# A change to a kernel

A Trainium2 kernel in Tile. Each change is traced through the code before it is run; then its result is given, and at the end why.

## The inputs

From the reference program:

~~~python
D_MODEL = 1024
BATCH = 1
SEQ = 512
DEPTH = 1
MIX_WIDTH = D_MODEL
GLA_HEADS = 4
GLA_DV = MIX_WIDTH // 2 // GLA_HEADS
GLA_DK = GLA_DV // 2
GLA_GATE_RANK = 16
GLA_GATE_NORM = 16.0
GLA_CHUNK = 64
SWA_HEAD_DIM = 64
SWA_Q_HEADS = MIX_WIDTH // 2 // SWA_HEAD_DIM
SWA_KV_HEADS = 2
SWA_BLOCK = 128
SWA_WINDOW = 128
REL_BUCKETS = 32
REL_MAX_DIST = 128
D_FF = 4 * D_MODEL
NORM_EPS = 1e-6
COL_SIZES = (
    GLA_HEADS * GLA_DK,
    GLA_HEADS * GLA_DK,
    GLA_HEADS * GLA_DV,
    GLA_HEADS * GLA_DV,
    2 * GLA_GATE_RANK,
    SWA_Q_HEADS * SWA_HEAD_DIM,
    SWA_KV_HEADS * SWA_HEAD_DIM,
    SWA_KV_HEADS * SWA_HEAD_DIM,
)
IN_COLS = int(sum(COL_SIZES))
SPLITS = [int(s) for s in np.cumsum(COL_SIZES)[:-1]]
DEPTH_2 = 2
HEAD_DIM = 64
Q_HEADS = 8
KV_HEADS = 2
GROUP = Q_HEADS // KV_HEADS
ATTN_WIDTH = Q_HEADS * HEAD_DIM
KV_WIDTH = KV_HEADS * HEAD_DIM
WINDOW = 128
BLOCK = 128
POOL_WIDTH = D_MODEL - ATTN_WIDTH
POOL_WINDOWS = (2, 4, 8, 16)
CONV_K = 31
def setup_inputs(seed=0):
    out = dict(first_inputs(seed))
    for name, value in second_inputs(seed + 1).items():
        if name != "x":
            out[name + "_2"] = value
    return out
def setup_inputs(seed=0):
    import zlib
    import numpy as np
    out = dict(_drawn_inputs(seed))
    spreads = {}
    factors = {'gla_norm': 2.888,
     'swa_sink': 64.0,
     'norm_mix_post': 2.937,
     'norm_mlp_pre': 10.244,
     'norm_mlp_post': 13.203,
     'a_sinks_2': 24.874,
     'c_dw_b_2': 15.511,
     'c_ln_b_2': 48.02,
     'pre_norm_2': 2.671,
     'post_norm_2': 11.351,
     'b_pool_scale_2': 3.141,
     'c_ln_g_2': 18.327}
    for name, (base, spread) in spreads.items():
        noise = np.random.default_rng([zlib.crc32(name.encode()), seed]).standard_normal(out[name].shape)
        drawn = base * np.exp(spread * noise) if base else spread * noise
        out[name] = __import__('jax').numpy.asarray(drawn.astype(out[name].dtype))
    for name, factor in factors.items():
        out[name] = (out[name] * factor).astype(out[name].dtype)
    return out
~~~

## The kernel

This version passes the check below. Parts that the changes do not touch are left out, as marked.

~~~python
from contextlib import ExitStack, contextmanager, nullcontext
import concourse.bass as bass
import concourse.tile as tile
from concourse import mybir
from concourse._compat import with_exitstack
F32 = mybir.dt.float32
F32R = mybir.dt.float32r
U32 = mybir.dt.uint32
AF = mybir.ActivationFunctionType
ALU = mybir.AluOpType
AX = mybir.AxisListType
PSUM = bass.MemoryType.PSUM
DRAM = bass.MemoryType.DRAM
T = 512
D = 1024
EPS = 1e-6
PARTS = ((0, 256), (256, 256))
PE_BLOCK, N_PE = 7, 16
LN_STEPS = 2
EARLY = 4
FULL, HA, HB = (0, 512), (0, 256), (256, 256)
CONV_AFTER = {0: ((0, *FULL, 31),), 1: ((1, *FULL, 0),), 2: ((2, *FULL, 6),), 3: ((3, *FULL, 0),), 4: ((4, *FULL, 31),), 5: ((5, *FULL, 0),), 6: (), 7: ()}
CONV_A = ((6, *HA, 31), (7, *HA, 0))
CONV_B = ((6, *HB, 31), (7, *HB, 0))
DONE = (0,1,2,3,4,5,6,7)
LO = [(0, 0)] * 12
POOL_LO = (1, 3)
LO_MLP = [(0, 0), (1, 1)]
LO_EVEN = [(1, 1), (1, 1)]
TP, PR = 14, 3
PRIO = 1000
PRIO2 = 2500
PRIO0 = 1000
C_IDENT, C_MF, C_MB, C_EDGE, C_SCAN = 0, 128, 256, 384, 448
C_CONST = 960
C_ALIBI = 2048
PSUM_BANKS = {"acc": 2, "s": 2, "tp": 2, "o": 1, "m": 1}
class Net:
    def __init__(self, ctx, tc):
        self.tc, self.nc = tc, tc.nc
        p = lambda name, bufs, **kw: ctx.enter_context(tc.tile_pool(name=name, bufs=bufs, **kw))
        self.const = p("const", 1)
        self.big = p("big", 13)
        self.wp = p("wp", 3)
        self.whp = p("whp", 4)
        self.tp = p("tp", TP)
        self.sqp = p("sqp", 2)
        self.prp = p("prp", PR)
        self.small = p("small", 4)
        self.dram = p("dram", 1, space=DRAM)
        self.psp = {t: p("ps_" + t, n, space=PSUM) for t, n in PSUM_BANKS.items()}
    def b8(self, dt=F32, name="b8"):
        return self.big.tile([128, 4, T], dt, tag="b8", name=name)
    def t2(self, shape=(128, T), dt=F32, name="t2"):
        return self.tp.tile(list(shape), dt, tag="t2", name=name)
    def ps(self, tag, shape=(128, T), name=None):
        return self.psp[tag].tile(list(shape), F32, tag=tag, name=name or "ps_" + tag)
    def xbuf(self):
        return Act([self.b8(F32R, "xh0"), self.b8(F32R, "xh1")], [self.b8(F32R, "xl0"), self.b8(F32R, "xl1")])
    def warm(self, func, after):
        with self.tc.issue_after(after.ins):
            self.nc.scalar.activation(out=self.idle, in_=self.eps, func=func)
    def split_into(self, hi, lo, src):
        nc = self.nc
        nc.scalar.activation(out=hi, in_=src, func=AF.Copy)
        nc.vector.tensor_tensor(out=lo, in0=src, in1=hi.bitcast(F32), op=ALU.subtract)
    def unit(self, loads, width=256, paired=False, dst=None, lo_eng=None, prio=PRIO):
        nc = self.nc
        ctx = self.tc.high_priority(prio) if prio else nullcontext()
        with ctx:
            n = 1024 // width
            raw = self.wp.tile([128, n, width], F32, tag="w", name="w")
            for d, src in loads(raw):
                nc.sync.dma_start(out=d, in_=src)
            if dst is None:
                dst = [(self.whp.tile([128, n, width], F32R, tag="wh", name="wh"),
                        self.whp.tile([128, n, width], F32R, tag="wl", name="wl"))]
            n //= len(dst)
            for d, (hi, lo) in enumerate(dst):
                rw = raw[:, d * n:(d + 1) * n]
                if paired:
                    split = lambda t, f: [t.rearrange(f, v=2, j=2)[:, :, :, i, :] for i in range(2)]
                    rv = split(rw, "p k (v j d) -> p k v j d")
                    hv, lv = (split(t, "p k (j v d) -> p k v j d") for t in (hi, lo))
                else:
                    rv, hv, lv = [rw], [hi], [lo]
                for r, h, l in zip(rv, hv, lv):
                    nc.scalar.activation(out=h, in_=r, func=AF.Copy)
                    (lo_eng or nc.vector).tensor_tensor(out=l, in0=r, in1=h.bitcast(F32), op=ALU.subtract)
        return [(hi[:, k, :], lo[:, k, :]) for hi, lo in dst for k in range(n)]
    def slab(self, *args, **kw):
        return [u for us in self.slab_steps(*args, **kw) for u in us]
    def slab_steps(self, w, c0, r0=0, width=256, rows="n", cols="n", dst=(None, None), lo=(0, 0), prio=PRIO):
        for kh in range(2):
            a = r0 + kh * 512
            def loads(raw, kh=kh, a=a):
                if rows == f"m{kh}":
                    for kv in range(2):
                        yield raw[kv * 64:(kv + 1) * 64], w[
                            a + kv * 256:a + (kv + 1) * 256, c0:c0 + width
                        ].rearrange("(j d) c -> d j c", d=64)
                elif cols == "p":
                    for kv in range(2):
                        yield raw[:, :, kv * 128:(kv + 1) * 128], w[
                            a:a + 512, c0 + kv * 256:c0 + kv * 256 + 128
                        ].rearrange("(k p) c -> p k c", p=128)
                else:
                    yield raw, w[a:a + 512, c0:c0 + width].rearrange("(k p) c -> p k c", p=128)
            yield self.unit(loads, width, cols == "p", dst[kh], self.nc.gpsimd if lo[kh] else None, prio)
    def fm(self, us, i, x, t0=0, nt=T, width=128, tag="acc"):
        nc = self.nc
        ps = self.ps(tag, [width, nt])
        n = 0
        for k, (hi, lo) in enumerate(us):
            xh, xl = x.hi(k, t0, nt), x.lo(k, t0, nt)
            for a, b in ((hi, xh), (hi, xl), (lo, xh)):
                nc.tensor.matmul(out=ps, lhsT=a[:, i * width:(i + 1) * width], rhs=b, start=n == 0, stop=n == 23)
                n += 1
        return ps
    def tm(self, us, x, tb, width=256):
        nc = self.nc
        ps = self.ps("acc", [128, width])
        n = 0
        for k, (hi, lo) in enumerate(us):
            xh, xl = x.hi(k, tb * 128, 128), x.lo(k, tb * 128, 128)
            for a, b in ((xh, hi), (xh, lo), (xl, hi)):
                nc.tensor.matmul(out=ps, lhsT=a, rhs=b, start=n == 0, stop=n == 23)
                n += 1
        return ps
class Act:
    def __init__(self, h, l):
        self.h, self.l = h, l
    def hi(self, k, t0=0, nt=T):
        return self.h[k // 4][:, k % 4, t0:t0 + nt]
    def lo(self, k, t0=0, nt=T):
        return self.l[k // 4][:, k % 4, t0:t0 + nt]
class InOrder:
    def __init__(self, tc):
        self.tc, self.last = tc, {}
    @contextmanager
    def __call__(self):
        traced = self.tc.nc.cur_bb.bb.instructions
        n = len(traced)
        yield
        for ins in traced[n:]:
            if ins.engine not in (mybir.EngineType.DVE, mybir.EngineType.Activation):
                continue
            if ins.engine in self.last:
                self.tc.add_manual_dep(ins, self.last[ins.engine], mybir.DependencyInfo(
                    mybir.DependencyClass.NoSync, mybir.DependencyReason.DATA), reason="issue order")
            self.last[ins.engine] = ins.name
class Norm:
    def __init__(self, net, eng=None, tag="sq"):
        self.net, self.acc, self.seen = net, net.t2(name="nacc"), set()
        self.eng, self.tag = eng or net.nc.vector, tag
    def add(self, src, t0, nt):
        net, nc = self.net, self.net.nc
        acc = self.acc[:, t0:t0 + nt]
        first = [p for p in PARTS if t0 <= p[0] < t0 + nt and p not in self.seen]
        self.seen.update(first)
        if first:
            nc.scalar.activation(out=acc, in_=src, func=AF.Square)
        else:
            sq = net.sqp.tile([128, nt], F32, tag=self.tag, name="sq")
            nc.scalar.activation(out=sq, in_=src, func=AF.Square)
            self.eng.tensor_tensor(out=acc, in0=acc, in1=sq, op=ALU.add)
    def finish(self, t0, nt):
        st = colsum(self.net, [self.acc[:, t0:t0 + nt]], nt)
        return spread(self.net, rsqrt_cols(self.net, st, nt // 128, 1.0 / D), nt)
def colsum(net, srcs, nt, tag="m"):
    nc = net.nc
    n = nt // 128
    st = net.ps(tag, [128, n], name="st")
    for i in range(n):
        for j, src in enumerate(srcs):
            nc.tensor.matmul(out=st[:, i:i + 1], lhsT=src[:, i * 128:(i + 1) * 128], rhs=net.ones[:, 0:1],
                             start=j == 0, stop=j == len(srcs) - 1)
    return st
def rsqrt_cols(net, src, n, scale, tag="r"):
    nc = net.nc
    r = net.small.tile([128, n], F32, tag=f"{tag}{n}", name="r")
    for i, (d, s) in enumerate([(r[:, i:i + 1], s) for i, s in enumerate(src)] if isinstance(src, list) else [(r, src)]):
        net.last_root = nc.scalar.activation(out=d, in_=s, func=AF.Sqrt, scale=scale, bias=net.eps[:, 0:1])
    nc.vector.reciprocal(out=r, in_=r)
    return r
def spread(net, r, nt, tag="tp"):
    nc = net.nc
    rb = net.ps(tag, [128, nt], name="rb")
    for i in range(nt // 128):
        net.last = nc.tensor.matmul(out=rb[:, i * 128:(i + 1) * 128], lhsT=r[:, i:i + 1].to_broadcast([128, 128]),
                         rhs=net.ident, start=True, stop=True)
    return rb
def attention(net, q, kt, v, bias, sink, nsink, span, done):
    nc = net.nc
    def scores(n, kv):
        kb0, kb1 = max(0, n - 1), min(3, n + 1) if span == 3 else n
        off = (kb0 - (n - 1)) * 128
        w = (kb1 - kb0 + 1) * 128
        r = slice(kv * 64, kv * 64 + 64)
        nm, den, es = (net.small.tile([128, 4], F32, tag=t, name=t) for t in ("nm", "den", "es"))
        ls = []
        for j in range(4):
            s = net.ps("s", [128, w])
            nc.tensor.matmul(out=s, lhsT=q[r, j, n * 128:(n + 1) * 128], rhs=kt[r, kb0 * 128:kb0 * 128 + w],
                             start=True, stop=True)
            l = net.t2([128, w], name="l")
            hd = kv * 4 + j
            nc.vector.tensor_tensor_reduce(out=l, in0=s, in1=bias[kv][:, j, off:off + w], scale=-1.0,
                                           scalar=nsink[:, hd:hd + 1], op0=ALU.add, op1=ALU.min,
                                           accum_out=nm[:, j:j + 1])
            nc.scalar.activation(out=l, in_=l, func=AF.Exp, scale=-1.0, bias=nm[:, j:j + 1],
                                 accum_out=den[:, j:j + 1])
            ls.append(l)
        nc.vector.tensor_tensor(out=es, in0=nm, in1=sink[:, kv * 4:kv * 4 + 4], op=ALU.add)
        nc.scalar.activation(out=es, in_=es, func=AF.Exp)
        return ls, den, es, kb0, w
    def sums(n, kv, o, st):
        ls, den, es, kb0, w = st
        r = slice(kv * 64, kv * 64 + 64)
        nc.vector.tensor_tensor(out=den, in0=den, in1=es, op=ALU.add)
        nc.vector.reciprocal(out=den, in_=den)
        for j in range(4):
            nc.vector.tensor_scalar(out=ls[j], in0=ls[j], scalar1=den[:, j:j + 1], scalar2=None, op0=ALU.mult)
        for i in range(w // 128):
            tps = net.ps("tp", [128, 4, 128])
            for j in range(4):
                nc.tensor.transpose(tps[:, j, :], ls[j][:, i * 128:(i + 1) * 128], net.ident)
            pt = net.t2([128, 4, 128], name="pt")
            if i % 2:
                nc.vector.tensor_copy(out=pt, in_=tps)
            else:
                nc.scalar.activation(out=pt, in_=tps, func=AF.Copy)
            nc.tensor.matmul(out=o[r, :], lhsT=v[:, kb0 + i, r], rhs=pt.rearrange("p j q -> p (j q)"),
                             start=i == 0, stop=i == w // 128 - 1)
    units = [(n, kv) for n in range(4) for kv in range(2)]
    st = scores(*units[0])
    yield
    o = None
    for i, (n, kv) in enumerate(units):
        nxt = scores(*units[i + 1]) if i < 7 else None
        yield
        if kv == 0:
            o = net.ps("o")
        sums(n, kv, o, st)
        if kv == 1:
            done(n, o.rearrange("p (j q) -> p j q", j=4))
        yield
        st = nxt
class Side:
    def __init__(self):
        self.q = []
    def add(self, gen):
        self.q.append(gen)
    def step(self, n=1):
        while n > 0 and self.q:
            try:
                next(self.q[0])
                n -= 1
            except StopIteration:
                self.q.pop(0)
    def drain(self):
        self.step(1 << 30)
def weave(main, side, per):
    due = 0.0
    for step in main:
        step()
        due += per
        while due >= 1.0:
            next(side, None)
            due -= 1.0
    for _ in side:
        pass
@with_exitstack
def net_kernel(ctx: ExitStack, tc: tile.TileContext, a, consts, onehot, out):
    nc = tc.nc
    net = Net(ctx, tc)
    const, small = net.const, net.small
    sync, pool = nc.sync, nc.gpsimd
    al = slice(0, 128)
    cs = const.tile([128, C_CONST], F32, name="cs")
    x_t = [net.b8(name="x_t"), net.b8(name="x_t")]
    x_d = a["x"][0]
    xv = [x_t[tb // 2].rearrange("p a t -> p (a t)")[:, (tb % 2) * D:(tb % 2 + 1) * D] for tb in range(4)]
# ... lines 284 to 288 left out
    rows0 = net.t2([8, 128], name="rows0")
    sync.dma_start(out=cs[:, C_IDENT:C_IDENT + 128], in_=consts[:, C_IDENT:C_IDENT + 128])
    sync.dma_start(out=rows0, in_=names[0][1].rearrange("o (k p) -> (o k) p", p=128))
    w_in = a["w_in"][0]
    for tb in range(2):
        sync.dma_start(out=xv[tb], in_=x_d[tb * 128:(tb + 1) * 128, :])
    net.ident = cs[:, C_IDENT:C_IDENT + 128]
    mask_f = cs[:, C_MF:C_MF + 128].bitcast(U32).unsqueeze(1).to_broadcast([128, 4, 128])
    mask_b = cs[:, C_MB:C_MB + 128].bitcast(U32).unsqueeze(1).to_broadcast([128, 4, 128])
    scan_m = cs[:, C_SCAN:C_SCAN + T]
    edge = cs[:, C_EDGE:C_EDGE + 64].rearrange("p (g t) -> p g t", g=4)
    net.ones = const.tile([128, 2], F32, name="ones")
    nc.vector.memset(net.ones, 1.0)
    net.eps = const.tile([128, 1], F32, name="eps")
    nc.vector.memset(net.eps, EPS)
    net.idle = const.tile([128, 1], F32, name="idle")
    vec = const.tile([128, 96], F32, name="vec")
    col = {nm: i * 8 for i, (nm, _) in enumerate(names)}
    g = lambda nm, k: vec[:, col[nm] + k:col[nm] + k + 1]
    pscale = lambda k: vec[:, 80 + k:81 + k]
    gateb = lambda h: vec[:, 84 + h:85 + h]
    vps = net.ps("m", [128, 8], name="vps0")
    nc.tensor.transpose(vps, rows0, net.ident[0:8, 0:8])
    nc.vector.tensor_copy(out=vec[:, 0:8], in_=vps)
    bias_t = const.tile([128, 8 * 384], F32, name="bias_t")
    ss = const.tile([128, 4], F32, name="ss")
    X = net.xbuf()
    first = InOrder(tc)
    def turn(tbs, tags):
        xp = [net.ps(t, [128, 2, 256], name="xT") for t in tags]
        for i, tb in enumerate(tbs):
            for k in range(8):
                nc.tensor.transpose(xp[k // 2][:, k % 2, i * 128:(i + 1) * 128], xv[tb][:, k * 128:(k + 1) * 128],
                                    net.ident)
        return xp
    def halves(xp, j, t0):
        src, ks = xp[j], (2 * j, 2 * j + 1)
        for i, k in enumerate(ks):
            nc.scalar.activation(out=X.hi(k, t0, 256), in_=src[:, i, :], func=AF.Copy, scale=g("norm_mix_pre", k))
        for i, k in enumerate(ks):
            nc.vector.scalar_tensor_tensor(out=X.lo(k, t0, 256), in0=src[:, i, :], scalar=g("norm_mix_pre", k),
                                           in1=X.hi(k, t0, 256).bitcast(F32), op0=ALU.mult, op1=ALU.subtract)
    def squares(tb):
        nc.scalar.activation(out=bias_t[:, (tb % 3) * D:(tb % 3 + 1) * D], in_=xv[tb], func=AF.Square,
                             accum_out=ss[:, tb:tb + 1])
    with first():
        squares(0)
        squares(1)
    us_kv = net.slab(w_in, 2080, prio=0)
    rel = const.tile([33, 8], F32, name="rel")
    nc.vector.memset(rel, -1e30)
    sync.dma_start(out=rel[0:32, :], in_=a["rel_bias"])
    oh = net.t2([33, 512], name="oh")
    sync.dma_start(out=oh, in_=onehot)
    lps = net.ps("acc", [8, 512], name="lps")
    nc.tensor.matmul(out=lps, lhsT=rel, rhs=oh, start=True, stop=True)
    line = net.t2([8, 512], name="line")
    nc.vector.tensor_copy(out=line, in_=lps)
    line_d = net.dram.tile([8, 512], F32, name="line_d")
    pool.dma_start(out=line_d, in_=line)
    bias = [bias_t[:, kv * 1536:(kv + 1) * 1536].rearrange("p (j s) -> p j s", j=4) for kv in range(2)]
    for tb in range(2, 4):
        sync.dma_start(out=xv[tb], in_=x_d[tb * 128:(tb + 1) * 128, :])
    xp = turn((0, 1), ("tp", "tp", "o", "m"))
    for j in range(4):
        halves(xp, j, 0)
    xp = turn((2, 3), ("acc", "acc", "tp", "tp"))
    kv_ps = [net.fm(us_kv, i, X, 0, 256, tag="s") for i in range(2)]
    for j in range(4):
        halves(xp, j, 256)
    kv_ps += [net.fm(us_kv, i, X, 256, 256, tag=t) for i, t in enumerate(("o", "m"))]
    us_q = []
    for step in net.slab_steps(w_in, 1568, cols="p", prio=0):
        us_q += step
    squares(2)
    squares(3)
    ld = line_d[:]
    for kv in range(2):
        pool.dma_start(out=bias[kv], in_=bass.AP(ld.tensor, ld.offset + kv * 2048, [[1, 128], [512, 4], [1, 384]]))
    r0 = const.tile([128, 4], F32, name="r0")
    nc.scalar.activation(out=r0, in_=ss, func=AF.Sqrt, scale=1.0 / D, bias=net.eps[:, 0:1])
    nc.vector.reciprocal(out=r0, in_=r0)
    rbp = spread(net, r0, T)
    rb = net.t2(name="rb0")
    nc.scalar.activation(out=rb, in_=rbp, func=AF.Copy)
    rows = net.t2([88, 128], name="rows")
    for i, (nm, ap) in enumerate(names[1:]):
        pool.dma_start(out=rows[i * 8:(i + 1) * 8, :], in_=ap.rearrange("o (k p) -> (o k) p", p=128))
    pool.dma_start(out=rows[72:76, :], in_=a["b_pool_scale_2"][0:1, :].rearrange("o (k p) -> (o k) p", p=128))
    pool.dma_start(out=rows[76:80, 0:64], in_=a["b_gate_fwd"][0:1, :].rearrange("o (h p) -> (o h) p", p=64))
    pool.dma_start(out=rows[76:80, 64:128], in_=a["b_gate_bwd"][0:1, :].rearrange("o (h p) -> (o h) p", p=64))
    vps = net.ps("tp", [128, 80], name="vps")
    nc.tensor.transpose(vps, rows[0:80, :], net.ident[0:80, 0:80])
    nc.vector.tensor_copy(out=vec[:, 8:88], in_=vps)
    def sinks(ap, nm):
        s = const.tile([128, 8], F32, name=nm)
        pool.dma_start(out=s, in_=ap.to_broadcast([128, 8]))
        ns = const.tile([128, 8], F32, name=nm + "n")
        nc.vector.tensor_scalar(out=ns, in0=s, scalar1=-1.0, scalar2=None, op0=ALU.mult)
        return s, ns
    sink1, nsink1 = sinks(a["swa_sink"][0:1, :], "sk1")
    gnorm = const.tile([128, 128], F32, name="gnorm")
    pool.dma_start(out=gnorm, in_=a["gla_norm"][0:1, :].to_broadcast([128, 128]))
    taps = const.tile([128, 8, 32], F32, name="taps")
    wg = net.t2([32, 4, 128], name="wg")
    pool.memset(wg, 0.0)
    pool.dma_start(out=wg[0:16, :, 0:64], in_=a["w_gate_up_fwd"][0].rearrange("r (h d) -> r h d", h=4))
    last = pool.dma_start(out=wg[16:32, :, 64:128], in_=a["w_gate_up_bwd"][0].rearrange("r (h d) -> r h d", h=4))
    with tc.issue_after(last.ins):
        pool.dma_start(out=cs[:, 128:C_CONST], in_=consts[:, 128:C_CONST])
    def scaled(dst, ps, t0=0, nt=T, scale=None, mul=None):
        m = (mul if mul is not None else rb)[:, t0:t0 + nt]
        if scale is None:
            nc.vector.tensor_tensor(out=dst, in0=ps, in1=m, op=ALU.mult)
        else:
            nc.vector.scalar_tensor_tensor(out=dst, in0=ps, scalar=scale, in1=m, op0=ALU.mult, op1=ALU.mult)
    def v_tok(vt):
        vps = net.ps("tp", [128, 4, 128], name="vps")
        for tb in range(4):
            nc.tensor.transpose(vps[:, tb, :], vt[:, tb * 128:(tb + 1) * 128], net.ident)
        v = net.t2([128, 4, 128], name="vs")
        nc.scalar.activation(out=v, in_=vps, func=AF.Copy)
        return v
    kt, vt = net.t2(name="kt"), net.t2(name="vt")
    for i, ps in enumerate(kv_ps):
        t0 = i // 2 * 256
        scaled((kt, vt)[i % 2][:, t0:t0 + 256], ps, t0, 256)
    q = net.b8(name="q_s")
    back = lambda t: t.rearrange("p (n c) -> p n c", c=128)
    for sl in range(2):
        us = us_q if sl == 0 else net.slab(w_in, 1568 + 128, cols="p")
        for j in range(2):
            ps = net.fm(us, j, X)
            nc.vector.scalar_tensor_tensor(out=back(q[:, sl * 2 + j, :])[:, :, ::-1], in0=back(ps), scalar=0.125,
                                           in1=back(rb), op0=ALU.mult, op1=ALU.mult)
    v = v_tok(vt)
    M = net.xbuf()
    def done1(n, o):
        tt = slice(n * 128, n * 128 + 128)
        o = o[:, :, ::-1]
        nc.scalar.activation(out=M.h[1][:, :, tt], in_=o, func=AF.Copy)
        nc.vector.tensor_tensor(out=M.l[1][:, :, tt], in0=o, in1=M.h[1][:, :, tt].bitcast(F32), op=ALU.subtract)
    q_g, k_g, b_g = net.b8(name="q_g"), net.b8(name="k_g"), net.b8(name="b_g")
    dec = const.tile([128, 4, 8], F32, name="dec")
    def gates():
        with tc.high_priority(PRIO):
            zraw = net.wp.tile([128, 8, 32], F32, tag="w", name="zraw")
            sync.dma_start(out=zraw, in_=w_in[:, 1536:1568].rearrange("(k p) c -> p k c", p=128))
            zh = net.whp.tile([128, 8, 32], F32R, tag="wh", name="zh")
            zl = net.whp.tile([128, 8, 32], F32R, tag="wl", name="zl")
            net.split_into(zh, zl, zraw)
        zu = [(zh[:, k, :], zl[:, k, :]) for k in range(8)]
        z = net.t2([32, T], name="z")
        nc.vector.tensor_tensor(out=z, in0=net.fm(zu, 0, X, width=32), in1=rb[0:32, :], op=ALU.mult)
        es = []
        for h in range(4):
            gp = net.ps(("tp", "tp", "m", "o")[h], name="gp")
            nc.tensor.matmul(out=gp, lhsT=wg[:, h, :], rhs=z, start=True, stop=True)
            e = net.t2(name="e")
            nc.scalar.activation(out=e, in_=gp, func=AF.Abs, bias=gateb(h))
            nc.vector.tensor_scalar(out=b_g[:, h, :], in0=gp, scalar1=gateb(h), scalar2=0.0, op0=ALU.add, op1=ALU.min)
            es.append(e)
        for e in es:
            nc.scalar.activation(out=e, in_=e, func=AF.Exp, scale=-1.0)
        for e in es:
            nc.scalar.activation(out=e, in_=e, func=AF.Ln, bias=1.0)
        for h in range(4):
            b = b_g[:, h, :]
            nc.vector.tensor_tensor(out=es[h], in0=b, in1=es[h], op=ALU.subtract)
            for rr, st_ in ((slice(0, 64), 1), (slice(64, 128), -1)):
                nc.vector.tensor_tensor_scan(out=b[rr, ::st_], data0=scan_m[rr], data1=es[h][rr, ::st_], initial=0.0,
                                             op0=ALU.mult, op1=ALU.add)
    def qk(c0, dst, scale):
        us = []
        def block(j):
            if not us:
                us.extend(net.slab(w_in, c0))
            ps = net.fm(us, j, X)
            t = net.t2(name="qk")
            scaled(t, ps, scale=scale)
            for i in range(2):
                for o in range(2):
                    nc.scalar.activation(out=dst[o * 64:o * 64 + 64, 2 * j + i, :], in_=t[i * 64:i * 64 + 64, :],
                                         func=AF.Copy)
        return [lambda j=j: block(j) for j in range(2)]
    main = [gates] + qk(256, k_g, None) + qk(0, q_g, 0.125)
    weave(main, attention(net, q, kt, v, bias, sink1, nsink1, 3, done1), 3.4)
    va = net.b8(name="va")
    ga = net.b8(name="ga")
    o_g = net.b8(name="o_g")
    oss = const.tile([128, 16], F32, name="oss")
    am = [net.t2([128, 4, 128], name=f"am{d}") for d in range(2)]
    Sh = [net.t2([128, 4, 128], name=f"S{i}") for i in range(2)]
    S = lambda rr, c: Sh[c // 4][rr, c % 4, :]
    for t in am + Sh:
        pool.memset(t, 0.0)
    chunks = lambda t: t.rearrange("p (c t) -> p c t", c=8)
    def gla():
        hs = {}
        def decays(h):
            b = b_g[:, h, :]
            b3 = chunks(b)
            d_ = dec[:, h, :]
            nc.scalar.activation(out=d_[0:64, :], in_=b3[0:64, :, 63], func=AF.Exp, scale=1.0 / 16)
            nc.scalar.activation(out=d_[64:128, :], in_=b3[64:128, :, 0], func=AF.Exp, scale=1.0 / 16)
            ki, qd, ks = net.t2(name="ki"), net.t2(name="qd"), net.t2(name="ks")
            nc.scalar.activation(out=ki, in_=b, func=AF.Exp, scale=-1.0 / 16)
            nc.scalar.activation(out=qd, in_=b, func=AF.Exp, scale=1.0 / 16)
            nc.vector.tensor_tensor(out=ki, in0=ki, in1=k_g[:, h, :], op=ALU.mult)
            nc.vector.tensor_tensor(out=ks.rearrange("p (c t) -> p c t", c=8), in0=chunks(ki),
                                    in1=d_.unsqueeze(2).to_broadcast([128, 8, 64]), op=ALU.mult)
            nc.vector.tensor_tensor(out=qd, in0=qd, in1=q_g[:, h, :], op=ALU.mult)
            kps = net.ps("tp", [128, 4, 128], name="kps")
            for tb in range(4):
                nc.tensor.transpose(kps[:, tb, :], ks[:, tb * 128:(tb + 1) * 128], net.ident)
            kst = net.t2([128, 4, 128], name="kst")
            nc.scalar.activation(out=kst, in_=kps, func=AF.Copy)
            hs[h] = ki, qd, kst
        def states(h):
            ki, qd, kst = hs[h]
            d_ = dec[:, h, :]
            ds = []
            for hf in range(2):
                dp = net.ps("s", [128, 4, 128], name="dp")
                for i in range(4):
                    c = i * 2 + hf
                    rr = slice((c % 2) * 64, (c % 2) * 64 + 64)
                    nc.tensor.matmul(out=dp[:, i, :], lhsT=kst[rr, c // 2, :], rhs=va[rr, c // 2, h * 128:(h + 1) * 128],
                                     start=True, stop=True)
                ds.append(dp)
            for step in range(7):
                for lo_, c, d in ((0, step, 1), (64, 7 - step, -1)):
                    rr = slice(lo_, lo_ + 64)
                    src = ds[c % 2][rr, c // 2, :]
                    if step == 0:
                        nc.scalar.activation(out=S(rr, c + d), in_=src, func=AF.Copy)
                    else:
                        nc.vector.scalar_tensor_tensor(out=S(rr, c + d), in0=S(rr, c), scalar=d_[rr, c:c + 1],
                                                       in1=src, op0=ALU.mult, op1=ALU.add)
            for d, mask in enumerate((mask_f, mask_b)):
                rr = slice(d * 64, d * 64 + 64)
                ap_ = net.ps("tp", [128, 4, 128], name="ap")
                for tb in range(4):
                    tt = slice(tb * 128, tb * 128 + 128)
                    nc.tensor.matmul(out=ap_[:, tb, :], lhsT=ki[rr, tt], rhs=qd[rr, tt], start=True, stop=True)
                nc.vector.copy_predicated(out=am[d], mask=mask, data=ap_)
        def outs(h):
            ki, qd, kst = hs.pop(h)
            vh = lambda tb: va[:, tb, h * 128:(h + 1) * 128]
            op_ = net.ps("o", [128, 4, 128], name="op")
            for tb in range(4):
                nc.tensor.matmul(out=op_[:, tb, :], lhsT=am[0][:, tb, :], rhs=vh(tb), start=True, stop=False)
                nc.tensor.matmul(out=op_[:, tb, :], lhsT=am[1][:, tb, :], rhs=vh(tb), start=False, stop=False)
                for i in range(2):
                    c = tb * 2 + i
                    nc.tensor.matmul(out=op_[i * 64:i * 64 + 64, tb, :], lhsT=qd[:, c * 64:c * 64 + 64], rhs=S(al, c),
                                     start=False, stop=True)
            sq = net.t2([128, 4, 128], name="sqo")
            nc.scalar.activation(out=sq, in_=op_, func=AF.Square)
            nc.scalar.activation(out=o_g[:, h, :], in_=op_.rearrange("p a b -> p (a b)"), func=AF.Copy)
            nc.vector.tensor_reduce(out=oss[:, h * 4:h * 4 + 4], in_=sq, axis=AX.X, op=ALU.add)
        decays(0)
# ... lines 551 to 559 left out
    def tok(c0, dst, eng):
        us = []
        def block(tb):
            if not us:
                us.extend(net.slab(w_in, c0))
            ps = net.tm(us, X, tb)
            nc.scalar.activation(out=dst(tb), in_=ps, func=AF.Copy, scale=r0[:, tb:tb + 1])
        return [lambda tb=tb: block(tb) for tb in range(4)]
    cols = lambda t, i: lambda tb: t[:, tb, i * 256:(i + 1) * 256]
    gla_side = gla()
    for step in tok(512, cols(va, 0), 0):
        step()
    weave(tok(768, cols(va, 1), 0) + tok(1024, cols(ga, 0), 0) + tok(1280, cols(ga, 1), 0), gla_side, 1.1)
    for tb in range(4):
        gt = ga[:, tb, :]
        nc.scalar.activation(out=gt, in_=gt, func=AF.Silu)
        gv = gt.rearrange("p (h d) -> p h d", h=4)
        pool.tensor_tensor(out=gv, in0=gv, in1=gnorm.unsqueeze(1).to_broadcast([128, 4, 128]), op=ALU.mult)
    ro = rsqrt_cols(net, oss, 16, 1.0 / 128)
    for h in range(4):
        tp = net.ps("tp", name="otp")
        for tb in range(4):
            ov = o_g[:, h, tb * 128:(tb + 1) * 128]
            nc.vector.scalar_tensor_tensor(out=ov, in0=ov, scalar=ro[:, h * 4 + tb:h * 4 + tb + 1],
                                           in1=ga[:, tb, h * 128:(h + 1) * 128], op0=ALU.mult, op1=ALU.mult)
            nc.tensor.transpose(tp[:, tb * 128:(tb + 1) * 128], ov, net.ident)
        net.split_into(M.hi(h), M.lo(h), tp)
    H = [net.b8(name="h"), net.b8(name="h")]
    class Post:
        def __init__(self, gpost, gpre, scaled=False, folded=True):
            self.gpost, self.gpre, self.scaled, self.folded = gpost, gpre, scaled, folded
            self.order = InOrder(tc)
            self.y = [net.b8(name="y"), net.b8(name="y")]
            self.norm = self.X = self.rb = None
        def yb(self, k, t0, nt):
            return self.y[k // 4][:, k % 4, t0:t0 + nt]
        def sq(self, src, t0, nt):
            if self.norm is None:
                self.norm = Norm(net)
            self.norm.add(src, t0, nt)
        def take(self, k, ps, t0, nt):
            nc.scalar.activation(out=self.yb(k, t0, nt), in_=ps, func=AF.Copy, scale=g(self.gpost, k))
            self.sq(ps, t0, nt)
        def finish(self, t0, nt):
            if self.X is None:
                self.X = net.xbuf()
                if not self.scaled:
                    self.rb = net.t2(name="rbs")
            X, order = self.X, self.order
            pair = lambda t, j: t[j // 2][:, (j % 2) * 2:(j % 2) * 2 + 2, t0:t0 + nt]
            acc = net.t2([128, 2, nt], name="nacc2")
            rb = self.norm.finish(t0, nt)
            def scale_y(j):
                if self.folded:
                    nc.vector.tensor_tensor(out=pair(self.y, j), in0=pair(self.y, j),
                                            in1=rb.unsqueeze(1).to_broadcast([128, 2, nt]), op=ALU.mult)
                    return
                for k in (j * 2, j * 2 + 1):
                    y = self.yb(k, t0, nt)
                    nc.vector.scalar_tensor_tensor(out=y, in0=y, scalar=g(self.gpost, k), in1=rb, op0=ALU.mult,
                                                   op1=ALU.mult)
            def add_h(j, eng):
                eng.tensor_tensor(out=pair(H, j), in0=pair(self.y, j), in1=pair(H, j), op=ALU.add)
            def hi(j):
                for k in (j * 2, j * 2 + 1):
                    nc.scalar.activation(out=X.hi(k, t0, nt), in_=H[k // 4][:, k % 4, t0:t0 + nt], func=AF.Copy,
                                         scale=g(self.gpre, k))
            def lo(j):
                for k in (j * 2, j * 2 + 1):
                    nc.vector.scalar_tensor_tensor(out=X.lo(k, t0, nt), in0=H[k // 4][:, k % 4, t0:t0 + nt],
                                                   scalar=g(self.gpre, k), in1=X.hi(k, t0, nt).bitcast(F32),
                                                   op0=ALU.mult, op1=ALU.subtract)
            sqs = []
            sts = [net.ps(t, [128, 1], name="st") for t in ("s", "s")] if self.scaled else None
            def square(j):
                d = acc if not sqs else net.prp.tile([128, 2, nt], F32, tag="pr", name="sn")
                nc.scalar.activation(out=d, in_=pair(H, j), func=AF.Square)
                sqs.append(d)
            def gather(i):
                nc.vector.tensor_tensor(out=acc, in0=acc, in1=sqs[i], op=ALU.add)
            for j in (0, 2):
                with order():
                    scale_y(j + 1)
                    add_h(j + 1, pool)
                    scale_y(j)
                    add_h(j, nc.vector)
                    if not self.scaled:
                        hi(j)
                        hi(j + 1)
                    if j == 2 or self.scaled:
                        square(j)
                        square(j + 1)
                    if self.scaled:
                        for sq in sqs[-2:]:
                            for i in range(2):
# ... lines 655 to 696 left out
        us = {}
# ... lines 698 to 710 left out
    A, B = PARTS
    LATE = [(k, None) for k in range(4)] + [(k, p) for p in PARTS for k in range(4, 8)]
    BOTH = [(k, p) for h in range(2) for p in PARTS for k in range(h * 4, h * 4 + 4)]
    def blocks(slab_of, order, x, sink, split, per=3):
        us = {}
        def get(s):
            if s not in us:
                us[s] = slab_of(s)
            return us[s]
        for t0, nt in PARTS if split else ():
# ... lines 721 to 726 left out
    def residual():
        for k in range(8):
            xk = net.t2([128, 4, 128], name="xk")
            sync.dma_start(out=xk, in_=x_d[:, k * 128:(k + 1) * 128].rearrange("(b p) c -> p b c", p=128))
            ps = net.ps("s", name="xT2")
            for tb in range(4):
                nc.tensor.transpose(ps[:, tb * 128:(tb + 1) * 128], xk[:, tb, :], net.ident)
            nc.scalar.activation(out=H[k // 4][:, k % 4, :], in_=ps, func=AF.Copy)
            yield
# ... lines 736 to 739 left out
    X, rb = post.X, post.rb
    w_up, w_down = a["w_up"][0], a["w_down"][0]
    post = Post("norm_mlp_post", "pre0", folded=False)
    for gi in range(4):
        F = net.xbuf()
        def relu2(k, ps, t0, nt):
            v_ = net.t2([128, nt], name="v_")
            nc.vector.scalar_tensor_tensor(out=v_, in0=ps, scalar=0.0, in1=rb[:, t0:t0 + nt], op0=ALU.max, op1=ALU.mult)
            nc.scalar.activation(out=F.hi(k, t0, nt), in_=v_, func=AF.Square)
            pool.tensor_tensor(out=v_, in0=v_, in1=v_, op=ALU.mult)
            nc.vector.tensor_tensor(out=F.lo(k, t0, nt), in0=v_, in1=F.hi(k, t0, nt).bitcast(F32), op=ALU.subtract)
# ... lines 751 to 764 left out
            def take(k, ps, t0, nt):
                y = post.yb(k, t0, nt)
                nc.vector.tensor_tensor(out=y, in0=y, in1=ps, op=ALU.add)
                post.sq(y, t0, nt)
            post.take = take
            out_gemm(lambda s: net.slab(w_down, s * 256, r0=gi * 1024), F, post, LATE)
    X, rb = post.X, post.rb
# ... lines 772 to 780 left out
        tps = net.ps("tp", [128, 4, 32], name="tps")
# ... lines 782 to 786 left out
    kt, vt = net.t2(name="kt"), net.t2(name="vt")
    def put_a(tag, ps, t0, nt):
        if tag[0] == "g":
            sg = sga[:, tag[1], t0:t0 + nt]
            scaled(sg, ps, t0, nt)
            nc.scalar.activation(out=sg, in_=sg, func=AF.Silu)
        elif tag[0] == "q":
            scaled(q[:, tag[1], t0:t0 + nt], ps, t0, nt, scale=0.125)
        else:
            scaled({"k": kt, "v": vt}[tag[0]][:, t0:t0 + nt], ps, t0, nt)
    def slab_a(s):
        return net.slab(wa, (768, 896, 512, 0, 128)[s], cols="n" if s == 2 else "p", lo=LO_EVEN[s] if s < 2 else (0, 0))
# ... lines 799 to 803 left out
    M = net.xbuf()
    def done2(n, o):
        tt = slice(n * 128, n * 128 + 128)
        y = net.t2([128, 4, 128], name="ya")
        nc.vector.tensor_tensor(out=y, in0=o, in1=sga[:, :, tt], op=ALU.mult)
        nc.scalar.activation(out=M.h[0][:, :, tt], in_=y, func=AF.Copy)
        nc.vector.tensor_tensor(out=M.l[0][:, :, tt], in0=y, in1=M.h[0][:, :, tt].bitcast(F32), op=ALU.subtract)
# ... lines 811 to 825 left out
    def gb_block(us, gq):
        if not us:
            us.extend(net.slab(wa, 1792 + (gq // 2) * 256))
        scaled(sgb[:, gq, :], net.fm(us, gq % 2, X))
    main = []
# ... lines 831 to 837 left out
        last = nc.scalar.activation(out=sg, in_=sg, func=AF.Silu)
# ... lines 839 to 850 left out
    X = post.X
    wc = a["c_w_in_2"][0]
    mean_w = const.tile([128, 128], F32, name="mean_w")
    nc.vector.memset(mean_w, 1.0 / D)
    mhalf = const.tile([128, 2], F32, name="mhalf")
# ... lines 856 to 859 left out
    def tap_range(k, t0, nt):
        lo_of = lambda s: max(s - t0, 0)
        src = lambda s: blk(gl, k)[:, t0 + lo_of(s) - s:t0 + nt - s]
        return lambda s: taps[:, k, 30 - s:31 - s], lo_of, src
    def conv_pe(k):
        _, z, src = tap_range(k, 0, T)
        cp = net.ps("o", name="cp")
        for s in range(N_PE):
            nc.tensor.matmul(out=cp[:, z(s):T], lhsT=diag[:, s], rhs=src(s), start=s == 0, stop=s == N_PE - 1)
        return cp
    queue = {}
    def note(key, ins):
        queue.setdefault(key, []).append(ins.ins)
        return ins
    def behind(*keys):
        st = ExitStack()
        for key in keys:
            for ins in queue.get(key, [])[-2:]:
                st.enter_context(tc.issue_after(ins))
        return st
    def conv(k, t0, nt, n_pool, cp=None):
# ... lines 881 to 883 left out
        for s in range(n_dve, 31):
# ... lines 885 to 892 left out
            pr = net.prp.tile([128, nt], F32, tag="pr", name="pr")
# ... lines 894 to 897 left out
        def add(s, out):
            return nc.vector.scalar_tensor_tensor(out=out, in0=src(s), scalar=tap(s), in1=cp[:, z(s):nt], op0=ALU.mult,
                                           op1=ALU.add)
# ... lines 901 to 917 left out
    def glu(usa, usb, i, k, parts):
        for t0, nt in parts:
            dst = blk(gl, k)[:, t0:t0 + nt]
            pb = net.fm(usb, i, X, t0, nt)
            pa = net.fm(usa, i, X, t0, nt)
            with tc.high_priority(PRIO):
                nc.scalar.activation(out=dst, in_=pb, func=AF.Sigmoid)
                nc.vector.tensor_tensor(out=dst, in0=pa, in1=dst, op=ALU.mult)
            side.step(5)
# ... lines 927 to 943 left out
        us = net.slab(wc, 2048 + s * 256, lo=LO[8 + s], prio=PRIO2)
# ... lines 945 to 949 left out
    wl = a["c_w_out_2"][0]
# ... lines 951 to 953 left out
    def wide(hf, u):
        if not hf:
            dst = None
        elif u < 2:
            dst = [(w8[:, u * 2 + d:u * 2 + d + 1], w2()) for d in range(2)]
        else:
            dst = [(w2(), w2()) for d in range(2)]
        ws[hf] += net.unit(lambda raw: [(raw, wl[u * 256:u * 256 + 256, hf * T:hf * T + T].rearrange(
            "(k p) c -> p k c", p=128))], T, dst=dst, prio=0)
# ... lines 963 to 968 left out
    Y = net.xbuf()
    def layer_norm(t0, nt):
        tt = slice(t0, t0 + nt)
# ... lines 972 to 978 left out
        for j in range(4):
# ... lines 980 to 982 left out
            sq = net.sqp.tile([128, 2, nt], F32, tag="sq", name="sn")
# ... lines 984 to 989 left out
        r = small.tile([128, nt // 128], F32, tag="rln", name="rln")
# ... lines 991 to 1006 left out
    ssq = const.tile([128, 4, 2], F32, name="ssq")
    def products(ps, tb, hf, k):
        xh, xl = Y.hi(k, tb * 128, 128), Y.lo(k, tb * 128, 128)
        hi, lo = ws[hf][k]
        for n, (a_, b_) in enumerate(((xh, hi), (xh, lo), (xl, hi))):
            nc.tensor.matmul(out=ps, lhsT=a_, rhs=b_, start=k == 0 and n == 0, stop=k == 7 and n == 2)
    def evict(ps, tb, hf):
        nc.vector.tensor_tensor(out=zt(tb)[:, hf * T:(hf + 1) * T], in0=ps, in1=gpost[:, hf * T:(hf + 1) * T], op=ALU.mult)
        sq = net.sqp.tile([128, T], F32, tag="sq", name="sq")
        nc.scalar.activation(out=sq, in_=ps, func=AF.Square, accum_out=ssq[:, tb, hf:hf + 1])
    def residual_out(tb):
        st = small.tile([128, 1], F32, tag="st1", name="st1")
        nc.vector.tensor_tensor(out=st, in0=ssq[:, tb, 0:1], in1=ssq[:, tb, 1:2], op=ALU.add)
        r = rsqrt_cols(net, st, 1, 1.0 / D)
        for hf in range(2):
            hT = net.ps("s", name="hT")
            for k in range(4):
                nc.tensor.transpose(hT[:, k * 128:(k + 1) * 128], H[hf][:, k, tb * 128:(tb + 1) * 128], net.ident)
            zv = zt(tb)[:, hf * T:(hf + 1) * T]
            nc.vector.scalar_tensor_tensor(out=zv, in0=zv, scalar=r[:, 0:1], in1=hT, op0=ALU.mult, op1=ALU.add)
            sync.dma_start(out=out[0, tb * 128:(tb + 1) * 128, hf * T:(hf + 1) * T], in_=zv)
# ... lines 1028 to 1053 left out
            ps = net.ps("acc", name="acc8")
# ... lines 1055 to 1058 left out
_INS = [
# ... lines 1060 to 1070 left out
    same = (p[:, None] // 64) == (p[None, :] // 64)
# ... lines 1072 to 1093 left out
def kernel(**inputs):
# ... lines 1095 to 1101 left out
    def put(name, arr):
        arr = _np.ascontiguousarray(arr)
        arrays[f"in_{name}_dram"] = arr
        return nc.dram_tensor(f"in_{name}_dram", arr.shape, _mybir.dt.from_np(arr.dtype), kind="ExternalInput").ap()
# ... lines 1106 to 1108 left out
    consts, onehot = put("shape_constants", c), put("shape_onehot", oh)
    out = nc.dram_tensor("out_0_dram", (1, T, D), _mybir.dt.float32, kind="ExternalOutput").ap()
# ... lines 1111 to 1115 left out
~~~

## The check

Each version is built for the chip and then run in the instruction-level simulator with its race detector on. The run must end, and the outputs must be finite and agree with the reference within bounds. A version can fail by a data race, a semaphore race, a deadlock, NaN or inf, wrong values, a read of memory that it has not written, or a refusal by the build. The simulator fills memory that was never written with NaN and refuses most reads of bytes that still belong to an earlier tile. Tile gives a tile its slot at its first write; tiles of one tag take their slots in the order in which the code first writes them, while other ready work may be reordered; a deadlock over slots is found when the kernel is built.

## Change 1, to the kernel above

~~~diff
--- before.py
+++ after.py
@@ -29,6 +29,7 @@
 LO_EVEN = [(1, 1), (1, 1)]
 TP, PR = 14, 3
 PRIO = 1000
+WV1 = 4.2
 PRIO2 = 2500
 PRIO0 = 1000
 C_IDENT, C_MF, C_MB, C_EDGE, C_SCAN = 0, 128, 256, 384, 448
@@ -357,6 +358,24 @@
     for j in range(4):
         halves(xp, j, 256)
     kv_ps += [net.fm(us_kv, i, X, 256, 256, tag=t) for i, t in enumerate(("o", "m"))]
+    wg = net.t2([32, 4, 128], name="wg")
+    rowg = net.t2([8, 128], name="rowg")
+    pool.memset(wg, 0.0)
+    pool.dma_start(out=rowg[0:4, :], in_=a["b_pool_scale_2"][0:1, :].rearrange("o (k p) -> (o k) p", p=128))
+    for i, nm in enumerate(("fwd", "bwd")):
+        pool.dma_start(out=rowg[4:8, i * 64:i * 64 + 64], in_=a["b_gate_" + nm][0:1, :].rearrange("o (h p) -> (o h) p", p=64))
+        pool.dma_start(out=wg[i * 16:i * 16 + 16, :, i * 64:i * 64 + 64],
+                       in_=a["w_gate_up_" + nm][0].rearrange("r (h d) -> r h d", h=4))
+    pool.dma_start(out=cs[:, 128:C_CONST], in_=consts[:, 128:C_CONST])
+    vps = net.ps("acc", [128, 8], name="vpsg")
+    nc.tensor.transpose(vps, rowg, net.ident[0:8, 0:8])
+    nc.vector.tensor_copy(out=vec[:, 80:88], in_=vps)
+    with nullcontext():
+        zraw = net.wp.tile([128, 8, 32], F32, tag="w", name="zraw")
+        sync.dma_start(out=zraw, in_=w_in[:, 1536:1568].rearrange("(k p) c -> p k c", p=128))
+        zh = net.whp.tile([128, 8, 32], F32R, tag="wh", name="zh")
+        zl = net.whp.tile([128, 8, 32], F32R, tag="wl", name="zl")
+        net.split_into(zh, zl, zraw)
     us_q = []
     for step in net.slab_steps(w_in, 1568, cols="p", prio=0):
         us_q += step
@@ -371,15 +390,12 @@
     rbp = spread(net, r0, T)
     rb = net.t2(name="rb0")
     nc.scalar.activation(out=rb, in_=rbp, func=AF.Copy)
-    rows = net.t2([88, 128], name="rows")
+    rows = net.t2([72, 128], name="rows")
     for i, (nm, ap) in enumerate(names[1:]):
         pool.dma_start(out=rows[i * 8:(i + 1) * 8, :], in_=ap.rearrange("o (k p) -> (o k) p", p=128))
-    pool.dma_start(out=rows[72:76, :], in_=a["b_pool_scale_2"][0:1, :].rearrange("o (k p) -> (o k) p", p=128))
-    pool.dma_start(out=rows[76:80, 0:64], in_=a["b_gate_fwd"][0:1, :].rearrange("o (h p) -> (o h) p", p=64))
-    pool.dma_start(out=rows[76:80, 64:128], in_=a["b_gate_bwd"][0:1, :].rearrange("o (h p) -> (o h) p", p=64))
-    vps = net.ps("tp", [128, 80], name="vps")
-    nc.tensor.transpose(vps, rows[0:80, :], net.ident[0:80, 0:80])
-    nc.vector.tensor_copy(out=vec[:, 8:88], in_=vps)
+    vps = net.ps("tp", [128, 72], name="vps")
+    nc.tensor.transpose(vps, rows, net.ident[0:72, 0:72])
+    nc.vector.tensor_copy(out=vec[:, 8:80], in_=vps)
     def sinks(ap, nm):
         s = const.tile([128, 8], F32, name=nm)
         pool.dma_start(out=s, in_=ap.to_broadcast([128, 8]))
@@ -390,12 +406,6 @@
     gnorm = const.tile([128, 128], F32, name="gnorm")
     pool.dma_start(out=gnorm, in_=a["gla_norm"][0:1, :].to_broadcast([128, 128]))
     taps = const.tile([128, 8, 32], F32, name="taps")
-    wg = net.t2([32, 4, 128], name="wg")
-    pool.memset(wg, 0.0)
-    pool.dma_start(out=wg[0:16, :, 0:64], in_=a["w_gate_up_fwd"][0].rearrange("r (h d) -> r h d", h=4))
-    last = pool.dma_start(out=wg[16:32, :, 64:128], in_=a["w_gate_up_bwd"][0].rearrange("r (h d) -> r h d", h=4))
-    with tc.issue_after(last.ins):
-        pool.dma_start(out=cs[:, 128:C_CONST], in_=consts[:, 128:C_CONST])
     def scaled(dst, ps, t0=0, nt=T, scale=None, mul=None):
         m = (mul if mul is not None else rb)[:, t0:t0 + nt]
         if scale is None:
@@ -409,34 +419,9 @@
         v = net.t2([128, 4, 128], name="vs")
         nc.scalar.activation(out=v, in_=vps, func=AF.Copy)
         return v
-    kt, vt = net.t2(name="kt"), net.t2(name="vt")
-    for i, ps in enumerate(kv_ps):
-        t0 = i // 2 * 256
-        scaled((kt, vt)[i % 2][:, t0:t0 + 256], ps, t0, 256)
-    q = net.b8(name="q_s")
-    back = lambda t: t.rearrange("p (n c) -> p n c", c=128)
-    for sl in range(2):
-        us = us_q if sl == 0 else net.slab(w_in, 1568 + 128, cols="p")
-        for j in range(2):
-            ps = net.fm(us, j, X)
-            nc.vector.scalar_tensor_tensor(out=back(q[:, sl * 2 + j, :])[:, :, ::-1], in0=back(ps), scalar=0.125,
-                                           in1=back(rb), op0=ALU.mult, op1=ALU.mult)
-    v = v_tok(vt)
-    M = net.xbuf()
-    def done1(n, o):
-        tt = slice(n * 128, n * 128 + 128)
-        o = o[:, :, ::-1]
-        nc.scalar.activation(out=M.h[1][:, :, tt], in_=o, func=AF.Copy)
-        nc.vector.tensor_tensor(out=M.l[1][:, :, tt], in0=o, in1=M.h[1][:, :, tt].bitcast(F32), op=ALU.subtract)
     q_g, k_g, b_g = net.b8(name="q_g"), net.b8(name="k_g"), net.b8(name="b_g")
     dec = const.tile([128, 4, 8], F32, name="dec")
     def gates():
-        with tc.high_priority(PRIO):
-            zraw = net.wp.tile([128, 8, 32], F32, tag="w", name="zraw")
-            sync.dma_start(out=zraw, in_=w_in[:, 1536:1568].rearrange("(k p) c -> p k c", p=128))
-            zh = net.whp.tile([128, 8, 32], F32R, tag="wh", name="zh")
-            zl = net.whp.tile([128, 8, 32], F32R, tag="wl", name="zl")
-            net.split_into(zh, zl, zraw)
         zu = [(zh[:, k, :], zl[:, k, :]) for k in range(8)]
         z = net.t2([32, T], name="z")
         nc.vector.tensor_tensor(out=z, in0=net.fm(zu, 0, X, width=32), in1=rb[0:32, :], op=ALU.mult)
@@ -458,6 +443,26 @@
             for rr, st_ in ((slice(0, 64), 1), (slice(64, 128), -1)):
                 nc.vector.tensor_tensor_scan(out=b[rr, ::st_], data0=scan_m[rr], data1=es[h][rr, ::st_], initial=0.0,
                                              op0=ALU.mult, op1=ALU.add)
+    gates()
+    kt, vt = net.t2(name="kt"), net.t2(name="vt")
+    for i, ps in enumerate(kv_ps):
+        t0 = i // 2 * 256
+        scaled((kt, vt)[i % 2][:, t0:t0 + 256], ps, t0, 256)
+    q = net.b8(name="q_s")
+    back = lambda t: t.rearrange("p (n c) -> p n c", c=128)
+    for sl in range(2):
+        us = us_q if sl == 0 else net.slab(w_in, 1568 + 128, cols="p")
+        for j in range(2):
+            ps = net.fm(us, j, X)
+            nc.vector.scalar_tensor_tensor(out=back(q[:, sl * 2 + j, :])[:, :, ::-1], in0=back(ps), scalar=0.125,
+                                           in1=back(rb), op0=ALU.mult, op1=ALU.mult)
+    v = v_tok(vt)
+    M = net.xbuf()
+    def done1(n, o):
+        tt = slice(n * 128, n * 128 + 128)
+        o = o[:, :, ::-1]
+        nc.scalar.activation(out=M.h[1][:, :, tt], in_=o, func=AF.Copy)
+        nc.vector.tensor_tensor(out=M.l[1][:, :, tt], in0=o, in1=M.h[1][:, :, tt].bitcast(F32), op=ALU.subtract)
     def qk(c0, dst, scale):
         us = []
         def block(j):
@@ -471,8 +476,8 @@
                     nc.scalar.activation(out=dst[o * 64:o * 64 + 64, 2 * j + i, :], in_=t[i * 64:i * 64 + 64, :],
                                          func=AF.Copy)
         return [lambda j=j: block(j) for j in range(2)]
-    main = [gates] + qk(256, k_g, None) + qk(0, q_g, 0.125)
-    weave(main, attention(net, q, kt, v, bias, sink1, nsink1, 3, done1), 3.4)
+    main = qk(256, k_g, None) + qk(0, q_g, 0.125)
+    weave(main, attention(net, q, kt, v, bias, sink1, nsink1, 3, done1), WV1)
     va = net.b8(name="va")
     ga = net.b8(name="ga")
     o_g = net.b8(name="o_g")
~~~

### Trace

1. Hunks in order.
 - Constants: adds `WV1 = 4.2`, a number for `weave`.
 - After the last `kv_ps +=`: `wg` and the new `rowg` [8,128] (tag t2), Pool memset and DMAs, the `cs[:, 128:]` load, a transpose into tag "acc", a copy into `vec[:, 80:88]`, and `zraw`/`zh`/`zl` (tags w, wh, wl) with `split_into`.
 - `rows`: shrinks from 88 to 72 rows; the transpose is [128,72] in "tp", and the copy goes to `vec[:, 8:80]`.
 - The old `wg` block and its `issue_after` around the `cs` load are gone.
 - `kt`, `vt`, their `scaled` loop, `q`, `v`, `M` and `done1` move down, below `gates`.
 - `gates()` loses its weight load and is called directly, before the `kt`/`vt` block.
 - `main` loses `gates`; the weave rate becomes 4.2.

2. `WV1`. `main` now has four blocks, and `attention` is advanced 4.2 times per block: 4, 4, 4, 4 with 0.8 left over, and then `for _ in side: pass` finishes it. The generator yields 1 + 8·2 = 17 times, and one `next` past the last yield ends it. The drain loop makes the rest harmless.

3. `rowg`: are all eight rows written before the transpose? `rowg[0:4, :]` takes 512 elements of pool scale as 4×128. `rowg[4:8, 0:64]` comes with i=0 and `rowg[4:8, 64:128]` with i=1. All 8×128 elements are covered. The transpose uses `net.ident[0:8, 0:8]`, which was loaded at the start through `cs[:, 0:128]`. Column 0..3 of the result goes to `vec` 80..83 (`pscale`) and 4..7 to 84..87 (`gateb`), with the forward bias on partitions 0–63. That is the old layout: rows 72..79 went to 8+72 = 80..87.

4. `rows` at 72: the old pool-scale rows started at 72, so nine names of eight rows fill 0..71. `vec[:, 8:80]` is 72 columns. Shapes agree with `net.ident[0:72, 0:72]`.

5. `wg`: `pool.memset(wg, 0.0)` covers all 32 partitions. i=0 writes `wg[0:16, :, 0:64]` and i=1 writes `wg[16:32, :, 64:128]`, the same regions as before. The DMA after the memset overlaps it, and Tile tracks that pair.

6. The `cs` tail load loses `issue_after`. Its reader in this stretch is `scan_m` = `cs[:, 448:960]` in the scan of `gates`, traced after the DMA, so a data dependency covers it. The removed edge was only issue order on the Pool queue. Nothing before it reads columns 128 up.

7. Weight slots. wh and wl have four slots each. `us_kv` takes 2, `zh` is the third, and the two units of `us_q` are the fourth and fifth. The fifth needs a `us_kv` tile, whose last readers are the `kv_ps` matmuls, traced earlier and ready once X is. `zh` is read by `net.fm(zu, 0, X, width=32)`; the following slab for `sl=1` comes after that. The w tag has three slots: each `raw` is released by its own split. No cycle there.

8. PSUM "acc", two slots: `lps`, two `xT` tiles, then `vpsg`, then the z product. The `xT` tiles are released by `halves(xp, j, 256)`, and `vpsg` by its copy. This closes.

9. PSUM "o" and "m", one slot each. Who holds them when `gates()` runs? `kv_ps += [net.fm(us_kv, i, X, 256, 256, tag=t) for i, t in enumerate(("o", "m"))]` puts `kv_ps[2]` in "o" and `kv_ps[3]` in "m". Their only readers are `scaled((kt, vt)[i % 2][:, t0:t0 + 256], ps, t0, 256)` with i=2 and i=3, which now stand after the call `gates()`. Before the change these reads stood before `gates`, so both banks were free.

10. `gates` by hand. h=0: `gp` in "tp"; `rbp` and `vps` are consumed by their copies, so it proceeds. h=1: the other "tp", likewise. h=2: `("tp", "tp", "m", "o")[h]` gives "m". The matmul is the first write of this `gp` and needs the single m slot, so it waits for the release of `kv_ps[3]`. h=3 needs "o" and waits for `kv_ps[2]`.

11. Could the scheduler simply run the later `scaled` instructions first? They need `rb`, which is ready, their PSUM sources, which are ready, and slots for `kt` and `vt`. Those are t2 tiles. The t2 first writes in code order are: ..., `rb0`, `rows`, `z`, `e` for h=0, 1, 2, 3, then `kt` (i=0), then `vt` (i=1). Tiles of one tag get their first write in that order. So `vt` may not be first written until `e` of h=2 and h=3 have been.

12. The first write of `e` at h=2 is `nc.scalar.activation(out=e, in_=gp, func=AF.Abs, bias=gateb(h))`, which reads `gp` in "m". The circle: `e`(2) needs `gp`(2); `gp`(2) needs the m slot; the m slot needs `scaled` with i=3 into `vt`; `vt` needs its turn in t2 behind `e`(2). h=3 closes the same kind of circle through "o", `kv_ps[2]` and `kt`.

13. Does the number of t2 slots break the circle? Live around there are `wg`, `rb0`, `z` and four `e`, besides a few released tiles, well under 14. Space is not what blocks `vt`; the order of first writes does, so free slots do not help. The bank counts 2+2+2+1+1 = 8 leave no second slot for "m" or "o".

14. Remaining places. `q`, `v_tok`, `M` and `done1` are the same text, and their inputs `X`, `rb` and `vt` exist. In b8 order, `q_g`, `k_g`, `b_g` now precede `q_s` and `M`. `b_g` is first written in `gates`, while `k_g` and `q_g` are still written in `main`. The tags live then are `x_t` 2, X 4, `b_g`, `q_s`, M and the rest; the set is unchanged from the former point where all of them coexisted.

15. Weighing. The contents of `vec`, `wg` and `zh` hold up. The one fault is the circle of steps 9–12, which no schedule avoids under the t2 first-write order. It arises in slot allocation, before anything runs. The forecast is a slot deadlock found at build time.

Verdict before the run: it deadlocks (chance of passing: 4 in 100).

### Result

The version deadlocked.

~~~text
DeadlockException: Deadlock detected!
Tile gp_429 (needed by I-430, InstMatmult from kernel.py::431) is waiting for a slot of tag 'm' of pool 'ps_m' (bufs=1); all of that tag's slots are held by ps_m_293.
Tile gp_434 (needed by I-435, InstMatmult from kernel.py::431) is waiting for a slot of tag 'o' of pool 'ps_o' (bufs=1); all of that tag's slots are held by ps_o_268.
Tile ps_acc_888 (needed by I-889, InstMatmult from kernel.py::118) is waiting for a slot of tag 'acc' of pool 'ps_acc' (bufs=2); all of that tag's slots are held by ps_acc_611, ps_acc_740.
Tile wh_1297 (needed by I-1299, InstActivation from kernel.py::89) is waiting for a slot of tag 'wh' (without tag= or offset=, a tile's tag is its name) of pool 'whp' (bufs=4); all of that tag's slots are held by wh_1181, wh_1187, wh_878, wh_884.
Tile w_1508 (needed by I-1509, InstDMACopy from kernel.py::75) is waiting for a slot of tag 'w' (without tag= or offset=, a tile's tag is its name) of pool 'wp' (bufs=3); all of that tag's slots are held by w_1295, w_1301, w_1502.
If the tiles on a line above must be live at the same time, raise bufs= for their tag or give some of them another tag.
  line 1116, in kernel: with _tile.TileContext(nc, schedule_with_timeline_sim=True) as tc:
~~~

## Trying a fix

Steps 9 to 12 found it: gp_429 waits for "m", held by ps_m_293 (kv_ps[3]), and gp_434 for "o", held by ps_o_268 (kv_ps[2]). The repair has to trace the kt/vt reads before `gates()`, which also puts their first t2 writes ahead of every e.

~~~diff
--- before.py
+++ after.py
@@ -444,9 +444,9 @@
                 nc.vector.tensor_tensor_scan(out=b[rr, ::st_], data0=scan_m[rr], data1=es[h][rr, ::st_], initial=0.0,
                                              op0=ALU.mult, op1=ALU.add)
-    gates()
     kt, vt = net.t2(name="kt"), net.t2(name="vt")
     for i, ps in enumerate(kv_ps):
         t0 = i // 2 * 256
         scaled((kt, vt)[i % 2][:, t0:t0 + 256], ps, t0, 256)
+    gates()
     q = net.b8(name="q_s")
     back = lambda t: t.rearrange("p (n c) -> p n c", c=128)
~~~

The four scaled reads need only rb, their banks and two t2 slots, so "m" and "o" come free before gp asks for them. Live t2 tiles around gates become at most wg, rowg, rb0, rows, kt, vt, z and four e: 11 of 14. The waits on acc, wh and w are likely downstream, through qk tiles queued in t2 behind vt. A second slot fault hidden in the weave remains possible, but attention now overlaps fewer t2 tiles than when gates ran inside it. Chance of passing: 88 in 100.

The patched version passed the check.

The run confirms that the patch cures the fault in the check; it was not run on a chip. The moved loads, `rowg`, `WV1` and `gates()` ahead of `q` stay, though no run tested them singly. Given up is `gates()` preceding the four k/v scalings. The forecast's "at most" 11 leaves out `rows0`, `oh` and `line`; even if all were still held, 14 of 14 would fit. No second place shows. The try's "has to" is too strong: a tag of their own for `kt` and `vt` would also open the circle, though no run tested that.

## Why change 1 failed

The rule that decides the case is stated with the check: Tile gives a tile its slot at its first write, and tiles of one tag are first written in the order of the code. The later `scaled` calls therefore cannot slip past the waiting `gp` tiles, although their inputs are ready. Before the change, `gates` ran from `main`, after the `kt`/`vt` loop, which had already emptied both one-slot tags.

On a chip. The build stops while the instructions are being ordered, so no program exists and nothing reaches a chip.

The trace in hindsight. The forecast before the first run was right; steps 9 to 12 decided it. Step 13's sum also holds: 2+2+2+1+1 = 8 banks, and t2 slots were not short.

Step 14 is false where it says "The tags live then are `x_t` 2, X 4, `b_g`, `q_s`, M". `rb` needs `squares(0)` to `squares(3)`, and X needs the transposes, so the last printed reads of `x_t` are over by then. Its words "all of them coexisted" fail as well: 2 + 4 + 1 + 4 + 3 = 14 tiles against 13 in `big`. Its "In b8 order, `q_g`, `k_g`, `b_g` now precede `q_s` and `M`" holds for the `tile()` calls only. Slots go by first write, and there only `b_g` moves ahead of `q_s`, while `k_g` and `q_g` are still first written in `main`, after it. The patched version shows that the b8 order, the moved loads and `WV1` together build and run in the simulator.

To carry over. When a block is moved ahead of the code that reads earlier tiles, list the tags the block uses whose slots those tiles may all hold. Then check whether the readers, which now come later, must first write tiles of a tag behind first writes in the block that wait for such a slot.
